# A change to a kernel

A Trainium2 kernel in raw Bass. Each change is traced through the code before it is run; then its result is given, and at the end why.

## The inputs

From the reference program:

~~~python
D_MODEL = 1024
BATCH = 1
SEQ = 512
DEPTH = 2
N_MEM = 256
HEAD_DIM = 64
N_MEM_HEADS = 4
MEM_WIDTH = N_MEM_HEADS * HEAD_DIM
CONV_WIDTH = D_MODEL - MEM_WIDTH
CONV_K = 3
N_Q_HEADS = CONV_WIDTH // HEAD_DIM
N_KV_HEADS = 4
GROUP = N_Q_HEADS // N_KV_HEADS
Q_WIDTH = N_Q_HEADS * HEAD_DIM
KV_WIDTH = N_KV_HEADS * HEAD_DIM
A_PROJ = 3 * CONV_WIDTH + MEM_WIDTH
B_PROJ = Q_WIDTH + MEM_WIDTH
WINDOW = 128
BLOCK = 128
REL_BUCKETS = 32
REL_MAX_DIST = 128
D_FF = ((8 * D_MODEL + 3 * 256 - 1) // (3 * 256)) * 256
N_A = DEPTH // 2
N_B = DEPTH - N_A
EPS = 1e-5
DEPTH_2 = 1
NSA_HEADS = 8
NSA_KV_GROUPS = 2
NSA_HEAD_DIM = 64
NSA_WIDTH = NSA_HEADS * NSA_HEAD_DIM
NSA_KV_WIDTH = NSA_KV_GROUPS * NSA_HEAD_DIM
CMP_LEN = 32
CMP_STRIDE = 16
CMP_HIDDEN = 256
SEL_BLOCK = 64
SEL_TOPN = 16
WINDOW_2 = 512
Q_BLOCK = 128
ROPE_THETA = 500000.0
ROPE_DIM = NSA_HEAD_DIM // 4
RET_HEADS = 4
RET_QK_DIM = 128
RET_V_DIM = 256
RET_QK_WIDTH = RET_HEADS * RET_QK_DIM
RET_CHUNK = 128
def setup_inputs(seed=0):
    out = dict(first_inputs(seed))
    for name, value in second_inputs(seed + 1).items():
        if name != "x":
            out[name + "_2"] = value
    return out
def setup_inputs(seed=0):
    import zlib
    import numpy as np
    out = dict(_drawn_inputs(seed))
    spreads = {}
    factors = {'kv_norm': 4.045,
     'b_sinks': 6.336,
     'mem_norm': 7.334,
     'b_nsa_gate_2': 8.0,
     'cmp_pe_k_2': 64.0,
     'cmp_pe_v_2': 8.0}
    for name, (base, spread) in spreads.items():
        noise = np.random.default_rng([zlib.crc32(name.encode()), seed]).standard_normal(out[name].shape)
        drawn = base * np.exp(spread * noise) if base else spread * noise
        out[name] = __import__('jax').numpy.asarray(drawn.astype(out[name].dtype))
    for name, factor in factors.items():
        out[name] = (out[name] * factor).astype(out[name].dtype)
    return out
~~~

## The kernel

This version passes the check below. Parts that the changes do not touch are left out, as marked.

~~~python
import math
import concourse.bass as bass
import numpy as np
from concourse import mybir
F32 = mybir.dt.float32
R32 = mybir.dt.float32r
BF16 = mybir.dt.bfloat16
ACT = mybir.ActivationFunctionType
ALU = mybir.AluOpType
AX = mybir.AxisListType
P = 128
S = 512
D = 1024
KT = D // P
NMEM = 256
HD = 64
FF = 2816
FT = FF // P
HALF = FT // 2
TB = S // P
CT = 6
RAW = 4
SLOT = HALF * P
SCALE = HD ** -0.5
EPS_A = 1e-5
EPS_B = 1e-6
MASKED = -1.0e30
GROUP = 3
NREL = 383
(G_MEM, G_MIX0, G_FFN0, G_KV, G_MIX1, G_FFN1, G_FINAL, G_PRE) = range(8)
N_QM0 = 0
N_CONV0 = 2
N_MEMKV = 5
N_CONV = 13
N_OUT0 = 28
N_FFN0 = 36
N_DOWN0 = 80
N_QM1 = 96
N_KV0 = 98
N_Q0 = 100
N_KV1 = 103
N_Q1 = 105
N_OUT1 = 108
N_OUT2 = 116
N_FFN1 = 124
N_DOWN1 = 168
N_SECOND = 184
N_GATE = 194
N_RET = 195
N_ZN = 211
N_MA = 215
N_ZR = 231
N_MB = 239
N_FIN = 255
N_END = 263
B_MA = N_MA - N_SECOND - 1
V_MIX0, V_MEM, V_FFN0, V_MIX1, V_FFN1, V_LAST, V_PRE = range(7)
SQUARES = 9
FIRST_TILES = [6, 7, 0, 1, 2]
LATE_TILES = [3, 4, 5]
NCMP = 31
CLEN = 32
CSTRIDE = 16
GH = 4
RH = 4
RDV = 256
EMPTY = -1.0e29
TINY = float(np.finfo(np.float32).tiny)
def out_index(n):
    return n if n <= N_DOWN0 else n - 8 if n <= N_DOWN1 else n - 16
def build(nc, a, out):
    K1 = 1024
    ROW = 2 * K1
    base = (nc.sbuf_base + 31) // 32 * 32
    limit = nc.sbuf_base + 212800
    lead = [base]
    main = [(base + ROW - 1) // ROW * ROW]
    first_row = main[0]
    g0 = (limit - 2 * FT * ROW) // ROW * ROW
    rest = [g0 + 2 * FT * ROW]
    def at(name, shape, dtype, offset):
        return nc.alloc_sbuf_tensor_at(name, shape, dtype, offset=offset)
    def sb(region, name, shape, dtype=F32):
        size = int(np.prod(shape[1:])) * (2 if dtype == BF16 else 4)
        t = at(name, shape, dtype, region[0])
        region[0] += (size + 31) // 32 * 32
        return t
    x = sb(main, "x", [P, KT, S])
    a_hi = sb(main, "a_hi", [P, KT, S], R32)
    a_lo = sb(main, "a_lo", [P, KT, S], R32)
    raw = sb(main, "raw", [P, RAW, SLOT])
    w_hi = sb(main, "w_hi", [P, 2, SLOT], R32)
    w_lo = sb(main, "w_lo", [P, 2, SLOT], R32)
    tmp_at = main[0]
    tmp = sb(main, "tmp", [P, 4, S])
    rstd = sb(main, "rstd", [P, S])
    diag_at = main[0]
    diag = sb(main, "diag", [P, TB, P])
    acc = sb(main, "acc", [P, S])
    mk1_at = main[0]
    mk1 = sb(main, "mk1", [P, 2, NMEM])
    mv1 = sb(main, "mv1", [P, 2, NMEM])
    acc2 = sb(main, "acc2", [P, S])
    perm = sb(main, "perm", [P, 2, P])
    w2 = sb(main, "w2", [P, 2, 2, HD])
    ident = sb(main, "ident", [P, P])
    masks = sb(main, "masks", [P, 2 * P + TB * NCMP], BF16)
    vc = sb(main, "vc", [NCMP, 2, HD])
    ones = sb(lead, "ones", [P, P])
    gate_n = sb(lead, "gate_n", [P, TB, 24])
    hid = sb(lead, "hid", [P, 2, 2, 2 * NCMP])
    gains = sb(rest, "gains", [P, 8, KT])
# ... lines 113 to 149 left out
    table = at("table", [12, NREL], F32, g0 + 84 * K1)
    rb = at("rb", [33, 12], F32, g0 + 86 * K1)
    onehot = at("onehot", [33, NREL], F32, g0 + 86 * K1 + 256)
# ... lines 153 to 163 left out
    bias = at("bias", [P, 12, 256], F32, g0 + 74 * K1)
# ... lines 165 to 193 left out
    on = at("on", [P, TB, RDV], F32, g0 + 32 * K1)
# ... lines 195 to 261 left out
    post_rs = sem("post_rs")
    fin_scaled = sem("fin_scaled")
    out_dve = sem("out_dve")
    out_pool = sem("out_pool")
    table_mm = sem("table_mm")
    table_ready = sem("table_ready")
    table_out = sem("table_out")
    sinks_ready = sem("sinks_ready")
    bias_in = sem("bias_in")
    kv_hi_ready = sem("kv_hi_ready")
    kv_lo_ready = sem("kv_lo_ready")
    v_turned = sem("v_turned")
    vn_ready = sem("vn_ready")
    sw_scores = sem("sw_scores")
    sw_max = sem("sw_max")
    sw_sink = sem("sw_sink")
    sw_exp = sem("sw_exp")
    sw_den = sem("sw_den")
    sw_probs = sem("sw_probs")
    sw_turned = sem("sw_turned")
    sw_pT = sem("sw_pT")
    sw_pv = sem("sw_pv")
    ys_hi_ready = sem("ys_hi_ready")
    ys_lo_ready = sem("ys_lo_ready")
    out_done = sem("out_done")
    sq2_ready = sem("sq2_ready")
    acc2_ready = sem("acc2_ready")
    gain_ready = sem("gain_ready")
    pre_step = sem("pre_step")
    small2_in = sem("small2_in")
    rope_in = sem("rope_in")
    w1k_in = sem("w1k_in")
    w1v_in = sem("w1v_in")
    rope_mm = sem("rope_mm")
    rope_cos = sem("rope_cos")
    rope_sin = sem("rope_sin")
    rope_ready = sem("rope_ready")
    turn_mm = sem("turn_mm")
    turn_ready = sem("turn_ready")
    windows_ready = sem("windows_ready")
    cmp_hidden = sem("cmp_hidden")
    cmp_gelu = sem("cmp_gelu")
    cmp_turned = sem("cmp_turned")
    cmp_hid = sem("cmp_hid")
    cmp_mm = sem("cmp_mm")
    kc_clear = sem("kc_clear")
    cmp_ready = sem("cmp_ready")
    x1_ready = sem("x1_ready")
    gate_sig = sem("gate_sig")
    gate_mm = sem("gate_mm")
    gate_ready = sem("gate_ready")
    cm_scores = sem("cm_scores")
    cm_step = sem("cm_step")
    cm_exp = sem("cm_exp")
    cm_probs = sem("cm_probs")
    cm_turned = sem("cm_turned")
    cm_pT = sem("cm_pT")
    ns_scores = sem("ns_scores")
    ns_max = sem("ns_max")
    ns_exp = sem("ns_exp")
    ns_den = sem("ns_den")
    ns_probs_d = sem("ns_probs_d")
    ns_probs_a = sem("ns_probs_a")
    ns_turned = sem("ns_turned")
    ns_pTd = sem("ns_pTd")
    ns_pTa = sem("ns_pTa")
    ns_pv = sem("ns_pv")
    oa_ready = sem("oa_ready")
    decay_in = sem("decay_in")
    rt_scores = sem("rt_scores")
    rt_att = sem("rt_att")
    rt_out = sem("rt_out")
    rt_stats = sem("rt_stats")
    rt_var = sem("rt_var")
    rt_pow = sem("rt_pow")
    rt_norm = sem("rt_norm")
    rt_turned = sem("rt_turned")
    rt_ob0 = sem("rt_ob0")
    rt_ob1 = sem("rt_ob1")
    gated = sem("gated")
# ... lines 342 to 348 stand in the diff
        keys = 256 if b else P
        return hp, b, keys, (b - 1) * P if b else 0
    NSW = 8
    MEM_LAG = (3, 2)
    MEM_AT = ({N_CONV + 3: 0, N_CONV + 9: 1}, {N_QM1 + 3: 0, N_QM1 + 5: 1})
    SW_AT = {N_KV1 + u if u < TB else N_OUT1 + u - TB: u for u in range(NSW)}
    mem_out_bank = (2, 1)
    def late_width(n):
        return len(FIRST_TILES) * P if N_OUT1 <= n < N_OUT2 else len(LATE_TILES) * P if N_OUT2 <= n < N_FFN1 else KT * P
    NS = 16
    NS_FIRST, RT_FIRST = N_RET, N_ZN + 2
    def ns_unit(u):
        return u // 4, u % 4 // 2, u % 2, (u // 4 + 1) * P
    def short(n):
        return N_MA <= n < N_ZR and (n - N_MA) % 2 == 1
    def width(n):
        return 24 * KT if n == N_GATE else GH * P if N_MA <= n < N_ZR and (n - N_MA) % 2 else KT * P
    ROPE = {N_SECOND: (0, kcr[:]), **{N_SECOND + 4 + t: (0, qn[:, t, :]) for t in range(GH)},
            N_SECOND + 8: (0, ks[:]), N_SECOND + 9: (0, kw[:])}
    for h in range(RH):
        ROPE[N_RET + 4 * h] = (1, qr[:, h, :])
        ROPE[N_RET + 4 * h + 1] = (1, kr[:, h, :])
    TURN = {N_SECOND + 2: vs[:], N_SECOND + 3: vw[:]}
    for f in range(2 * RH):
        TURN[N_RET + 4 * (f // 2) + 2 + f % 2] = vr[:, :, f * P:(f + 1) * P]
    ROPES, TURNS = sorted(ROPE), sorted(TURN)
    def turn_step(n):
        return N_SECOND + 4 if n == N_SECOND else N_SECOND + 5 if n == N_SECOND + 2 else n + 2
    def handled(n):
        return [m for m in ROPES + TURNS if turn_step(m) == n]
    def on_tensor(n):
        return [m for m in handled(n) if m in TURN or ROPE[m][0] == 0]
    def turn_bank(n):
        return 7 if n >= N_RET else 5 + n % 2
    def strip_of(n):
        return tmp[:, n % 4, :] if n < N_RET else t2[:, n % 2, :]
    def turned_before(n):
        order = [m for t in range(N_SECOND, N_END) for m in handled(t)]
        i = order.index(n)
        return sum(m in ROPE for m in order[:i]), sum(m in TURN for m in order[:i])
    def read_of(n):
        r, t = turned_before(n)
        return r + (n in ROPE), t + (n in TURN)
    def gated_index(n):
        if n < N_MA:
            return n - N_ZN
        if n < N_ZR:
            return 4 + (n - N_MA) // 2
        return 12 + n - N_ZR if n < N_MB else 20 + (n - N_MB) // 2
    def out_bank(n):
        return n % 2 if n < N_OUT2 else (1, 4)[n % 2]
    def bank_of(n):
        if n >= N_SECOND:
            if n < N_GATE:
                return n % 4
            return 0 if n < RT_FIRST + 6 else n % 2
        if n < N_CONV:
            return n % 6
        if n < N_QM1:
            return n % 2
        if n < N_QM1 + 4:
            return (0, 1, 6, 1)[n - N_QM1]
        return 4 if n >= N_OUT1 + 5 and n % 2 else 0
    with nc.Block() as block:
        @block.sync
        def _(sp):
            def load(n, slot, src, w):
                sp.wait_ge(w_lo_ready, n - (RAW - 1))
                sp.dma_start(raw[:, slot, 0:w], src).then_inc(raw_in[slot], 16)
            mid = KT * P // 2
            sp.dma_start(raw[:, 0, 0:mid], a["w8"][0][:, 0:mid]).then_inc(first_in, 16)
            for j in (1, 3):
                sp.dma_start(x[:, 2 * j:2 * j + 2, :], a["xT"][:, 2 * j:2 * j + 2, :]).then_inc(x_in[j], 16)
                if j == 1:
                    sp.dma_start(raw[:, 0, mid:KT * P], a["w8"][0][:, mid:KT * P]).then_inc(raw_in[0], 16)
            for n in range(1, RAW):
                sp.dma_start(raw[:, n, 0:KT * P], a["w8"][n]).then_inc(raw_in[n], 16)
            sp.dma_start(ident[:], a["ident"]).then_inc(const_in, 16)
            sp.dma_start(conv_w[:], a["conv_w"]).then_inc(const_in, 16)
            sp.dma_start(memx[:], a["memT"]).then_inc(mem_in, 16)
# ... lines 429 to 482 left out
        def _(pool):
# ... lines 484 to 536 left out
            for i, n in enumerate(m for t in range(N_SECOND, N_END) for m in handled(t) if m in ROPE):
                kind, dst = ROPE[n]
                pool.wait_ge(rope_in, 16 * 2)
                pool.wait_ge(lin_read, out_index(n) + 1)
                pool.tensor_tensor(dst, strip_of(n), (rope_n, rope_r)[kind][:, 0, :], ALU.mult)\
# ... lines 542 to 544 left out
                turned = rot_r[:, i % 2, :] if kind else strip_of(n)
# ... lines 546 to 563 left out
        def _(act):
# ... lines 565 to 583 left out
            def operand(k, g):
                act.activation(a_hi[:, k, :], x[:, k, :], ACT.Copy, scale=gains[:, g, bass.ds(k, 1)])\
# ... lines 586 to 589 left out
            def residual(k, q, v, g, slot, first=False):
# ... lines 591 to 594 left out
                if v == V_LAST:
                    if not first:
                        act.wait_ge(acc2_ready, k)
                    act.activation(sq2[:, slot, :], x[:, k, :], ACT.Square,
                                   scale=gains[:, G_FINAL, bass.ds(k, 1)]).then_inc(sq2_ready, 1)
                if not isinstance(k, int):
                    operand(k, g)
            def mem_exps(layer, t):
                w, pm = 2 * layer + t, (pm0, pm1)[layer]
                if w:
                    act.wait_ge(mem_turned, 4 * w)
                for r in range(2):
                    act.wait_ge(mem_max, 2 * w + r + 1)
                    for b in range(TB):
                        act.activation(pm[:, r, b, :],
                                       ps[:, 2 + 2 * r + b // 2, b % 2 * NMEM:(b % 2 + 1) * NMEM],
                                       ACT.Exp, bias=nmx[:, r, b:b + 1],
                                       accum_out=den[:, r, b:b + 1]).then_inc(mem_exp, 1)
            def mem_evac(layer, t, r):
                w, pT = 2 * layer + t, (pmT0, pmT1)[layer]
                act.wait_ge(mem_turned, 4 * w + 2 * r + 2)
                if w:
                    act.wait_ge(mem_pv, w)
                act.activation(pT[:, r, 1, :], ps[:, 7, :], ACT.Copy).then_inc(mem_pT1, 1)
            def mem_out(layer, t):
                act.wait_ge(mem_pv, 2 * layer + t + 1)
                dst = ym_hi[:, t, :] if layer else y_hi[:, CT + t, :]
                act.activation(dst, ps[:, mem_out_bank[layer], :], ACT.Copy).then_inc(ym_hi_ready, 1)
            act.wait_ge(ones_ready, 1)
            act.activation(half[:], ones[:, 0:TB], ACT.Copy, scale=-0.5).then_inc(half_ready, 1)
            mid = KT * P // 2
            act.wait_ge(first_in, 16)
            act.activation(w_hi[:, 0, 0:mid], raw[:, 0, 0:mid], ACT.Copy).then_inc(first_hi, 1)
            act.wait_ge(gains_in, 16)
            for k in range(KT):
                act.wait_ge(x_in[k // 2], 16)
                operand(k, G_MIX0)
                if k == 1:
                    act.wait_ge(raw_in[0], 16)
                    act.activation(w_hi[:, 0, mid:KT * P], raw[:, 0, mid:KT * P], ACT.Copy)\
                        .then_inc(w_hi_ready, 1)
                if k == 5:
                    split(1, KT * P)
            for k in range(KT):
                square(V_MIX0, k, k % 2, x[:, k, :], first=k < 2)
                if k == 3:
                    split(2, KT * P)
            def l0_strip(n):
                if N_CONV0 <= n < N_MEMKV:
                    return "ucb"[n - N_CONV0], 0
                if n >= N_CONV:
                    return "ucb"[(n - N_CONV) % 3], 1 + (n - N_CONV) // 3
                return "q" if n < N_CONV0 else "m", 0
            def conv_out(i):
                act.wait_ge(conv_step, 5 * i + 5)
                act.activation(y_hi[:, i, :], y_s[:], ACT.Copy).then_inc(yc_hi_ready, 1)
            for n in range(N_QM0, N_OUT0 + 1):
                kind, i = l0_strip(n - 1) if n else ("", 0)
                if n - MEM_LAG[0] in MEM_AT[0]:
                    mem_evac(0, MEM_AT[0][n - MEM_LAG[0]], 0)
                if n >= 2:
                    split(n + 1, KT * P)
                if n - MEM_LAG[0] in MEM_AT[0]:
                    mem_evac(0, MEM_AT[0][n - MEM_LAG[0]], 1)
                if kind == "b":
                    conv_out(i)
                if n in (1, 2):
                    act.wait_ge(mem_in, 16)
                    for k in range((n - 1) * KT // 2, n * KT // 2):
                        act.activation(mem_hi[:, k, :], memx[:, k, :], ACT.Copy,
                                       scale=gains[:, G_MEM, k:k + 1]).then_inc(mem_hi_ready, 1)
                if n == 4:
                    act.wait_ge(table_mm, 1)
                    act.activation(table[:], ps[0:12, 6, 0:NREL], ACT.Copy, scale=-1.0).then_inc(table_ready, 1)
                    act.wait_ge(small_in, 16 * 4)
                    act.activation(sinks[:], sinks[:], ACT.Copy, scale=-1.0).then_inc(sinks_ready, 1)
                if n == 4:
                    spread(V_MIX0, rstd[:])
                if n in (4, 5, 6, 7):
                    for k in range(2 * n - 8, 2 * n - 6):
                        square(V_MEM, k, k % 2, memx[:, k, :], NMEM, first=k < 2)
                if n == 9:
                    spread(V_MEM, rmem[:], NMEM)
                if n in MEM_AT[0]:
                    mem_exps(0, MEM_AT[0][n])
# ... lines 680 to 686 stand in the diff
                    residual(n - 1 - n0, out_index(n - 1), v, g, (n - 1 - n0) % 2, first=n - 1 - n0 < 2)
            def ffn(layer, n0, v, q0, r0):
                def body(i, first=False, last=False):
                    for j in range(2):
                        n = i * 4 + (n0 + 2 * j)
                        q = i * 4 + (q0 + 2 * j)
                        p = i * 2 + (FT * layer + j)
                        w = SLOT if last and j else KT * P
                        count = (i + (r0 + 1 + j)) * 16
                        m = i * 2 + j
                        if first and j == 0:
                            split(n + 2, w, 0, 2, count)
                            spread(v, rstd[:])
                        act.wait_ge(lin_read, q + 1)
                        act.activation(tmp[:, 2 * j, :], tmp[:, 2 * j, :], ACT.Silu).then_inc(silu_ready, 1)
                        if not (first and j == 0):
                            split(n + 2, w, 0, (2 * j + 2) % 4, count)
                        act.wait_ge(gu_ready, p + 1)
                        act.activation(g_hi[:, m, :], tmp[:, 2 * j + 1, :], ACT.Copy).then_inc(g_hi_ready, 1)
                        split(n + 3, w, 1, (2 * j + 3) % 4, count)
                body(0, first=True)
                with act.Fori(1, FT // 2 - 1, 1) as i:
                    body(i)
                body(FT // 2 - 1, last=True)
            def down(n0, q0, v, g, r0):
                def body(i, first=False, last=False):
                    for j in range(2):
                        n = i * 4 + (n0 + 2 * j)
                        w = KT * P if last and j else SLOT
                        count = (i + (r0 + 1 + (1 if j else 0))) * 16
                        split(n + 2, w, 0, (2 * j + 2) % 4, count)
                        residual(i * 2 + j, i * 2 + (q0 + j), v, g, j, first=first)
                        split(n + 3, w, 1, (2 * j + 3) % 4, count)
                body(0, first=True)
                with act.Fori(1, KT // 2 - 1, 1) as i:
                    body(i)
                body(KT // 2 - 1, last=True)
            out_phase(N_OUT0, V_FFN0, G_FFN0)
            ffn(0, N_FFN0, V_FFN0, out_index(N_FFN0), N_FFN0 // RAW)
            down(N_DOWN0, N_DOWN0, V_MIX1, G_MIX1, N_DOWN0 // RAW)
# ... lines 727 to 733 stand in the diff
                    .then_inc(kv_hi_ready, 1)
            def sw_exps(u, s):
                keys = sw_unit(u)[2]
                for g in range(GROUP):
                    act.wait_ge(sw_max, GROUP * (2 * u + s) + g + 1)
                    act.wait_ge(sw_sink, u + 1)
                    e = e_sw[:, u % 2, s, g, 0:1 + keys]
                    act.activation(e, e, ACT.Exp, bias=nmx[:, s, g:g + 1], scale=-1.0,
                                   accum_out=den[:, s, g:g + 1]).then_inc(sw_exp, 1)
            def sw_evac(u, s):
                act.wait_ge(sw_turned, 2 * u + s + 1)
                if u:
                    act.wait_ge(sw_pv, u)
                tiles = sw_unit(u)[2] // P
                act.activation(pT_sw[s][:, 0:tiles, :], ps[:, 6:6 + tiles, 0:GROUP * P], ACT.Copy)\
                    .then_inc(sw_pT, 1)
            def sw_out(u):
                hp, b, _, _ = sw_unit(u)
                act.wait_ge(sw_pv, u + 1)
                act.activation(y_hi[:, GROUP * hp:GROUP * hp + GROUP, b * P:(b + 1) * P],
                               ps[:, 1, 0:GROUP * P].rearrange("p (g t) -> p g t", g=GROUP),
                               ACT.Copy).then_inc(ys_hi_ready, 1)
            for n in range(N_QM1, N_OUT2 + 1):
                if n - 2 in MEM_AT[1]:
                    mem_evac(1, MEM_AT[1][n - 2], 0)
                if n - 1 in SW_AT:
                    sw_evac(SW_AT[n - 1], 0)
                if n > N_QM1:
                    split(n + 1, late_width(n + 1))
                if n == N_QM1 + 2:
                    spread(V_MIX1, rstd[:])
                if n - 2 in MEM_AT[1]:
                    mem_evac(1, MEM_AT[1][n - 2], 1)
                if n - 1 in SW_AT:
                    sw_evac(SW_AT[n - 1], 1)
                if n in MEM_AT[1]:
                    mem_exps(1, MEM_AT[1][n])
                if n in SW_AT:
                    for s in range(2):
                        sw_exps(SW_AT[n], s)
                if n - 2 in MEM_AT[1]:
                    mem_out(1, MEM_AT[1][n - 2])
                if n - 1 in SW_AT:
                    sw_out(SW_AT[n - 1])
            out_phase(N_OUT2, V_FFN1, G_FFN1)
            ffn(1, N_FFN1, V_FFN1, out_index(N_FFN1), N_FFN1 // RAW)
            act.wait_ge(gain_ready, 1)
            down(N_DOWN1, out_index(N_DOWN1), V_LAST, G_PRE, N_DOWN1 // RAW)
            act.wait_ge(lin_read, out_index(N_SECOND))
            act.dma_start(rope_n[:], a["rope"][0]).then_inc(rope_in, 16)
            act.dma_start(rope_r[:], a["rope"][1]).then_inc(rope_in, 16)
            def ns_exps(u):
                b, jp, br, keys = ns_unit(u)
                act.wait_ge(ns_max, u + 1)
                if u >= 2:
                    act.wait_ge(ns_turned, GH * (u - 1))
                for j in range(GH):
                    act.activation(p_n[:, u % 2, j, 0:keys], ps[:, 2 + j, 0:keys], ACT.Exp,
                                   bias=nmx[:, u % 2, j:j + 1], accum_out=den[:, u % 2, j:j + 1])\
                        .then_inc(ns_exp, 1)
            def ns_normalise(u):
                keys = ns_unit(u)[3]
                act.wait_ge(ns_den, 2 * u + 2)
                act.wait_ge(ns_exp, GH * u + GH)
                for j in (2, 3):
                    act.activation(p_n[:, u % 2, j, 0:keys], p_n[:, u % 2, j, 0:keys], ACT.Copy,
                                   scale=den[:, u % 2, j:j + 1]).then_inc(ns_probs_a, 1)
            def ns_evac(u, js):
                b, jp, br, keys = ns_unit(u)
                if u:
                    act.wait_ge(ns_pv, u)
                for j in js:
                    act.wait_ge(ns_turned, GH * u + j + 1)
                    act.activation(pT_n[:, 0:b + 1, j * P:(j + 1) * P],
                                   ps[:, 6 + j % 2, 0:keys].rearrange("p (c t) -> p c t", t=P), ACT.Copy)\
                        .then_inc(ns_pTa, 1)
            def ns_out(u):
                b, jp, br, keys = ns_unit(u)
                if jp and br:
                    act.wait_ge(ns_pv, u + 1)
                    act.activation(oa[:, :, b * P:(b + 1) * P],
# ... lines 815 to 845 left out
            for n in range(N_SECOND, N_END):
# ... lines 847 to 867 left out
                if n == N_SECOND + 8:
                    act.wait_ge(cmp_hidden, 1)
                    for i in range(2):
                        rows = slice(HD * i, HD * i + 2 * NCMP)
                        act.activation(hidT[:, i, :], ps[rows, 4, 0:256], ACT.Gelu_apprx_tanh)\
                            .then_inc(cmp_gelu, 1)
                if n == N_RET:
                    act.wait_ge(small2_in, 16 * 5)
                    act.wait_ge(lin_read, out_index(N_GATE) + 1)
                    act.activation(tmp[0:24, 2, :], tmp[0:24, 2, :], ACT.Sigmoid, bias=gate_b[:])\
# ... lines 878 to 896 left out
        def _(dve):
# ... lines 898 to 903 left out
            def operand(k, g, count):
                dve.wait_ge(a_hi_ready, count)
                dve.scalar_tensor_tensor(a_lo[:, k, :], x[:, k, :], gains[:, g, bass.ds(k, 1)],
# ... lines 907 to 912 left out
            def diagonal(v, tiles=TB, rs=rs):
                dve.wait_ge(norm_pow, v + 1)
                dve.tensor_tensor(diag[:, 0:tiles, :],
                                  ident[:].unsqueeze(1).to_broadcast([P, tiles, P]),
                                  rs[:, 0:tiles].unsqueeze(2).to_broadcast([P, tiles, P]), ALU.mult)\
# ... lines 918 to 937 left out
            def mem_normalise(layer, t, r):
# ... lines 939 to 942 left out
                dve.tensor_tensor(pm[:, r], pm[:, r], den[:, r, :].unsqueeze(2).to_broadcast([P, TB, NMEM]),
# ... lines 944 to 1042 left out
                if n == 8:
                    variance(V_MEM, EPS_A, 2)
                    diagonal(V_MEM, 2)
                if N_MEMKV + 6 <= n <= N_MEMKV + 9:
                    mv_evac(n - N_MEMKV - 6)
                if n in MEM_AT[0]:
                    for r in range(2):
                        mem_maxima(0, MEM_AT[0][n], r)
                if n - 1 in MEM_AT[0]:
                    for r in range(2):
                        mem_normalise(0, MEM_AT[0][n - 1], r)
                if n - MEM_LAG[0] in MEM_AT[0]:
                    mem_out(0, MEM_AT[0][n - MEM_LAG[0]])
            def out_phase(n0, g, count):
                for m in range(KT):
                    residual(m, n0 + m, out_bank(n0 + m))
                    operand(m, g, count + m + 1)
                    split(n0 + m + 2, late_width(n0 + m + 2))
            def ffn(layer, n0, v, q0):
                def body(i, first=False, last=False):
                    for j in range(2):
                        n = i * 4 + (n0 + 2 * j)
                        q = i * 4 + (q0 + 2 * j)
                        p = i * 2 + (FT * layer + j)
                        w = SLOT if last and j else KT * P
                        if first and j == 0:
                            diagonal(v)
                            split(n + 2, w, 0, 2)
                            dve.wait_ge(rstd_ready, v + 1)
                        scaled(n, 2 * j, tmp[:, 2 * j, :])
                        if not (first and j == 0):
                            split(n + 2, w, 0, (2 * j + 2) % 4)
                        scaled(n + 1, 2 * j + 1, tmp[:, 2 * j + 1, :])
                        dve.wait_ge(silu_ready, p + 1)
                        dve.wait_ge(lin_read, q + 2)
                        dve.tensor_tensor(tmp[:, 2 * j + 1, :], tmp[:, 2 * j, :], tmp[:, 2 * j + 1, :],
                                          ALU.mult).then_inc(gu_ready, 1)
                        dve.wait_ge(g_hi_ready, p + 1)
                        m = i * 2 + j
                        dve.tensor_tensor(g_lo[:, m, :], tmp[:, 2 * j + 1, :],
                                          g_hi[:, m, :].bitcast(F32), ALU.subtract)\
                            .then_inc(g_lo_ready, 1)
                        split(n + 3, w, 1, (2 * j + 3) % 4)
                variance(v, EPS_A)
                body(0, first=True)
                with dve.Fori(1, FT // 2 - 1, 1) as i:
                    body(i)
                body(FT // 2 - 1, last=True)
            def down(n0, g, count):
                def body(i, last=False):
                    for j in range(2):
                        n = i * 4 + (n0 + 2 * j)
                        m = i * 2 + j
                        w = KT * P if last and j else SLOT
                        split(n + 2, w, 0, (2 * j + 2) % 4)
                        residual(m, n + 1, j)
                        operand(m, g, i * 2 + (count + j + 1))
                        split(n + 3, w, 1, (2 * j + 3) % 4)
                with dve.Fori(0, KT // 2 - 1, 1) as i:
                    body(i)
                body(KT // 2 - 1, last=True)
            out_phase(N_OUT0, G_FFN0, KT)
            dve.wait_ge(table_out, 16)
            dve.tensor_tensor(gains[:, G_PRE, :], gains[:, G_PRE, :], gains[:, G_FINAL, :], ALU.mult)\
                .then_inc(gain_ready, 1)
            ffn(0, N_FFN0, V_FFN0, out_index(N_FFN0))
            down(N_DOWN0, G_MIX1, 2 * KT)
            for k in range(KT):
                dve.wait_ge(kv_hi_ready, k + 1)
                dve.scalar_tensor_tensor(kv_lo[:, k, :], x[:, k, :], gains[:, G_KV, k:k + 1],
                                         kv_hi[:, k, :].bitcast(F32), ALU.mult, ALU.subtract)\
                    .then_inc(kv_lo_ready, 1)
            def sw_maxima(u, s):
                hp, b, keys, _ = sw_unit(u)
                h = 2 * hp + s
                dve.wait_ge(sw_scores, u + 1)
                if u >= 2:
                    dve.wait_ge(sw_turned, 2 * u - 2)
                elif u:
                    dve.wait_ge(mem_pv, 4)
                else:
                    dve.wait_ge(mem_turned, 16)
                if u == 0:
                    dve.wait_ge(bias_in, 16)
                    dve.wait_ge(sinks_ready, 1)
                for g in range(GROUP):
                    head = GROUP * h + g
                    dve.tensor_tensor_reduce(e_sw[:, u % 2, s, g, 1:1 + keys],
                                             ps[:, 2 + 2 * s + g // 2, g % 2 * 256:g % 2 * 256 + keys],
                                             bias[:, head, 256 - keys:256], 1.0, sinks[:, head:head + 1],
                                             ALU.add, ALU.min, nmx[:, s, g:g + 1]).then_inc(sw_max, 1)
            def sw_normalise(u, s):
                keys = sw_unit(u)[2]
                dve.wait_ge(sw_exp, GROUP * (2 * u + s + 1))
                dve.reciprocal(den[:, s, 0:GROUP], den[:, s, 0:GROUP]).then_inc(sw_den, 1)
                dve.wait_ge(sw_den, 2 * u + s + 1)
                e = e_sw[:, u % 2, s, :, 1:1 + keys]
                dve.tensor_tensor(e, e, den[:, s, 0:GROUP].unsqueeze(2).to_broadcast([P, GROUP, keys]), ALU.mult)\
                    .then_inc(sw_probs, 1)
            def sw_out(u):
                hp, b, _, _ = sw_unit(u)
                dve.wait_ge(ys_hi_ready, u + 1)
                dve.tensor_tensor(y_lo[:, GROUP * hp:GROUP * hp + GROUP, b * P:(b + 1) * P],
                                  ps[:, 1, 0:GROUP * P].rearrange("p (g t) -> p g t", g=GROUP),
                                  y_hi[:, GROUP * hp:GROUP * hp + GROUP, b * P:(b + 1) * P].bitcast(F32),
                                  ALU.subtract).then_inc(ys_lo_ready, 1)
            def l1_epilogue(n):
                bank = bank_of(n)
                if n < N_KV0:
                    scaled(n, bank, qm1[:, n - N_QM1, :], SCALE)
                elif n in (N_KV0, N_KV1):
                    scaled(n, bank, kT[:, int(n == N_KV1), :])
                elif n in (N_KV0 + 1, N_KV1 + 1):
                    if n > N_KV1:
                        dve.wait_ge(v_turned, 1)
                    scaled(n, bank, vT[:])
                elif n < N_OUT1:
                    scaled(n, bank, qT[:, n - N_Q0 if n < N_KV1 else GROUP + n - N_Q1, :], -SCALE)
                else:
                    residual(n - N_OUT1, n, bank)
            for n in range(N_QM1, N_OUT2 + 1):
                if n == N_QM1 + 2:
                    diagonal(V_MIX1)
                    split(n + 1, KT * P)
                    dve.wait_ge(rstd_ready, V_MIX1 + 1)
                    l1_epilogue(N_QM1)
                if n >= N_QM1 + 2 and n - 1 not in SW_AT:
                    l1_epilogue(n - 1)
                if n in (N_Q0 + 2, N_OUT1):
                    t = int(n == N_OUT1)
                    dve.wait_ge(v_turned, t + 1)
                    dve.tensor_copy(vn[:, :, t * P:(t + 1) * P],
                                    ps[:, 7, :].rearrange("p (b f) -> p b f", b=TB)).then_inc(vn_ready, 1)
                if n - 1 in MEM_AT[1]:
                    for r in range(2):
                        mem_normalise(1, MEM_AT[1][n - 1], r)
                if n in SW_AT:
                    split(n + 1, late_width(n + 1))
                for half in range(2):
                    if n - 2 in MEM_AT[1]:
                        mem_evac(1, MEM_AT[1][n - 2], half)
                    if n in MEM_AT[1]:
                        mem_maxima(1, MEM_AT[1][n], half)
                    if n in SW_AT:
                        sw_maxima(SW_AT[n], half)
                if n > N_QM1 and n != N_QM1 + 2 and n not in SW_AT:
                    split(n + 1, late_width(n + 1))
                if n == N_QM1 + 1:
                    variance(V_MIX1, EPS_A)
                if n in SW_AT:
                    sw_normalise(SW_AT[n], 0)
                    l1_epilogue(n)
                    sw_normalise(SW_AT[n], 1)
                if n - 2 in MEM_AT[1]:
                    mem_out(1, MEM_AT[1][n - 2])
                if n - 1 in SW_AT:
                    sw_out(SW_AT[n - 1])
            for m in range(KT):
                residual(m, N_OUT2 + m, out_bank(N_OUT2 + m))
                if m:
                    operand(m - 1, G_FFN1, 3 * KT + m)
                split(N_OUT2 + m + 2, late_width(N_OUT2 + m + 2))
            operand(KT - 1, G_FFN1, 4 * KT)
            ffn(1, N_FFN1, V_FFN1, out_index(N_FFN1))
            dve.wait_ge(gain_ready, 1)
            down(N_DOWN1, G_PRE, 4 * KT)
            def rotate(n):
                kind, i = ROPE[n][0], turned_before(n)[0]
                dve.wait_ge(rope_in, 16 * 2)
                if kind:
# ... lines 1213 to 1221 left out
                dve.tensor_tensor(strip_of(n), ps[:, turn_bank(n), :], (rope_n, rope_r)[kind][:, 1, :],
# ... lines 1223 to 1227 left out
            def windows_of(i):
# ... lines 1229 to 1233 left out
                for g in range(2):
                    for odd in range(2):
                        of, to = slice(HD * g, HD * g + HD), slice(HD * odd, HD * odd + HD)
                        src = (kcr, vcr)[i][of].rearrange("p (c l o) -> p l c o", l=CSTRIDE // 2, o=2)
                        for w in range(2):
                            ls = slice(CSTRIDE // 2 * w, CSTRIDE // 2 * (w + 1))
                            place = pe2[of, i, odd, ls].unsqueeze(2).to_broadcast([HD, CSTRIDE // 2, NCMP])
# ... lines 1241 to 1243 left out
            def cmp_maxima():
# ... lines 1245 to 1252 left out
                for h, bank in enumerate((1, 7)):
                    s = ps[:, bank, 0:16 * NCMP].rearrange("p (k c) -> p k c", c=NCMP)
                    dve.tensor_tensor(p_c[:, h].rearrange("p k g c -> p (k g) c"), s,
                                      nm[:, h].unsqueeze(2).to_broadcast([P, 16, NCMP]), ALU.add)\
                        .then_inc(cm_step, 1)
            def cmp_normalise():
# ... lines 1259 to 1271 left out
                dve.tensor_tensor(p, p, d32[:].unsqueeze(2).to_broadcast([P, 32, NCMP]), ALU.mult)\
# ... lines 1273 to 1278 left out
            def ns_normalise(u):
# ... lines 1280 to 1289 left out
                dve.tensor_tensor(p_n[:, u % 2, 0:2, 0:keys], p_n[:, u % 2, 0:2, 0:keys],
                                  den[:, u % 2, 0:2].unsqueeze(2).to_broadcast([P, 2, keys]), ALU.mult)\
# ... lines 1292 to 1388 left out
            for n in range(N_SECOND, N_END):
# ... lines 1390 to 1450 left out
                if n == N_GATE:
                    dve.wait_ge(cmp_mm, 1)
                    dve.wait_ge(kc_clear, 1)
                    for g in range(2):
                        rows = slice(HD * g, HD * g + HD)
                        dve.tensor_copy(kc[rows, g * NCMP:(g + 1) * NCMP], ps[rows, 4, 256:256 + NCMP])\
# ... lines 1457 to 1494 left out
        def _(pe):
            def strip(n, hi, lo, bank, kt=KT, k0=0, cols=S, slot=None, start=True, stop=True,
                      ready=None, rows=P, late=None,
# ... lines 1498 to 1503 left out
                o = ps[0:rows, bank, 0:cols]
# ... lines 1505 to 1507 left out
                for at, k in enumerate(order):
# ... lines 1509 to 1514 left out
                    wh = w_hi[:, slot, k * rows:(k + 1) * rows]
                    wl = w_lo[:, slot, k * rows:(k + 1) * rows]
# ... lines 1517 to 1535 left out
            def mem_scores_of(layer, t):
# ... lines 1537 to 1545 left out
                for b in range(TB):
                    for r in range(2):
                        rows = slice(HD * r, HD * r + HD)
                        ins = pe.matmul(ps[:, 2 + 2 * r + b // 2, b % 2 * NMEM:(b % 2 + 1) * NMEM],
                                        q[rows, t, b * P:(b + 1) * P], mk[rows, t, :], start=True, stop=True)
# ... lines 1551 to 1582 left out
            for n in range(N_QM0, N_OUT0):
                if n == 4:
                    pe.wait_ge(small_in, 16 * 4)
                    pe.matmul(ps[0:12, 6, 0:NREL], rb[:], onehot[:], start=True, stop=True)\
# ... lines 1587 to 1662 left out
            def sw_scores_of(u):
# ... lines 1664 to 1669 left out
                for g in range(GROUP):
                    for s in range(2):
                        rows = slice(HD * s, HD * s + HD)
                        ins = pe.matmul(ps[:, 2 + 2 * s + g // 2, g % 2 * 256:g % 2 * 256 + keys],
                                        qT[rows, GROUP * hp + g, b * P:(b + 1) * P], kT[rows, hp, k0:k0 + keys],
# ... lines 1675 to 1809 left out
            def cmp_scores():
# ... lines 1811 to 1813 left out
                for h, bank in enumerate((1, 7)):
                    pe.matmul(ps[:, bank, 0:16 * NCMP].rearrange("p (b k c) -> p b k c", b=2, k=8), ident_b,
                              mask_c[:, 2 * h:2 * h + 2, :].unsqueeze(2).to_broadcast([P, 2, 8, NCMP]),
# ... lines 1817 to 1942 left out
            for n in range(N_SECOND, N_END):
# ... lines 1944 to 2025 left out
                else:
                    strip(n, a_hi, a_lo, bank_of(n), ready=(a_lo_ready, 4 * KT) if n == N_SECOND else None,
                          rows=24 if n == N_GATE else P,
# ... lines 2029 to 2036 left out
def relative_onehot():
    exact, count, far = 16, 32, 128
    dist = np.arange(2 * P - 1, 2 * P - 1 - NREL, -1)
# ... lines 2040 to 2043 left out
    out = np.zeros((33, NREL), np.float32)
# ... lines 2045 to 2082 left out
def kernel(**inputs):
# ... lines 2084 to 2087 left out
    order = head_order()
# ... lines 2089 to 2144 left out
    aps = {k: nc.dram_tensor(k, v.shape, mybir.dt.from_np(v.dtype), kind="ExternalInput").ap()
           for k, v in arrays.items()}
    out = nc.dram_tensor("out", (S, D), F32, kind="ExternalOutput").ap()
# ... lines 2148 to 2151 left out
~~~

## The check

Each version is built for the chip and then run in the instruction-level simulator with its race detector on. The run must end, and the outputs must be finite and agree with the reference within bounds. A version can fail by a data race, a semaphore race, a deadlock, NaN or inf, wrong values, a read of memory that it has not written, or a refusal by the build. The simulator fills memory that was never written with NaN and refuses most reads of bytes that still belong to an earlier tile.

## Change 1, to the kernel above

~~~diff
--- before.py
+++ after.py
@@ -342,7 +342,7 @@
     prod_ready = sem("prod_ready")
     zh_ready = sem("zh_ready")
     zl_ready = sem("zl_ready")
-    scratch = nc.dram_tensor("rel_scratch", (12, P, NREL), F32, kind="Internal").ap()
+    scratch = nc.dram_tensor("rel_scratch", (12, NREL), F32, kind="Internal").ap()
     stat_bank = 7
     def sw_unit(u):
         hp, b = u // TB, u % TB
@@ -680,7 +680,7 @@
                 if n - MEM_LAG[0] in MEM_AT[0]:
                     mem_out(0, MEM_AT[0][n - MEM_LAG[0]])
             act.wait_ge(table_ready, 1)
-            act.dma_start(scratch, table[:].unsqueeze(1).to_broadcast([12, P, NREL])).then_inc(table_out, 16)
+            act.dma_start(scratch, table[:]).then_inc(table_out, 16)
             def out_phase(n0, v, g):
                 for n in range(n0 + 1, n0 + KT + 1):
                     split(n + 1, late_width(n + 1))
@@ -727,7 +727,7 @@
             act.wait_ge(lin_read, out_index(N_QM1))
             act.wait_ge(table_out, 16)
             rows = bass.AP(tensor=scratch.tensor, offset=scratch.offset + P - 1,
-                           ap=[[NREL - 1, P], [P * NREL, 12], [1, 256]])
+                           ap=[[-1, P], [NREL, 12], [1, 256]])
             act.dma_start(bias[:], rows).then_inc(bias_in, 16)
             for k in range(KT):
                 act.activation(kv_hi[:, k, :], x[:, k, :], ACT.Copy, scale=gains[:, G_KV, k:k + 1])\
~~~

### Trace

1. Hunks in order.
 - The DRAM tensor `rel_scratch` shrinks from (12, 128, 383) to (12, 383) F32.
 - The ScalarE-queue store to `scratch` drops its broadcast over 128 copies and keeps `.then_inc(table_out, 16)`.
 - The load pattern changes from `[[NREL - 1, P], [P * NREL, 12], [1, 256]]` to `[[-1, P], [NREL, 12], [1, 256]]`. Its offset stays at P - 1 = 127, and `bias_in` and `bias` are untouched.

2. Old addressing. Partition p, head h, column j read 127 + 382p + 49024h + j. With rows of 383, that is row p of head h at column 127 - p + j, since 382p = 383p - p. All 128 rows of a head are copies of `table[h]`, so the value is table[h, 127 - p + j].

3. New addressing. The element is 127 - p + 383h + j, which is row h, column 127 - p + j.
 - p=0, h=0, j=0 gives 127.
 - p=64, h=5, j=100 gives 63 + 1915 + 100 = 2078, which is 5*383 + 163, column 163; the old column was 127 - 64 + 100 = 163.
 - p=127, h=11, j=255 gives 4213 + 255 = 4468, column 255.
 The values are the same everywhere, so the bias is bit for bit the earlier one.

4. Does any element leave the tensor or cross into a neighbouring head? The lowest column is 127 - 127 + 0 = 0 and the highest is 127 - 0 + 255 = 382 = NREL - 1. The lowest flat index is 0 and the highest is 383*11 + 382 = 4595, where the size is 12*383 = 4596. Both ends are exactly inside, and no row boundary is crossed.

5. Store shape. `table` is allocated as `[12, NREL]`, and `scratch` is now (12, 383), so both sides are 12 by 383 F32. Every one of the 4596 elements is written once, so the load finds nothing unwritten. Source partitions come from dim 0 in single-row steps. The slowest dim is 12, so 12 engines carry data. The Trainium skill's DMA page states that on HWDGE the sequencer adds the remaining 16 - k increments itself, so only the full 16 means landed; the target is 16.

6. Store to load ordering through DRAM. Both are issued from ScalarE's queue, and queue order alone would not order them. The line `act.wait_ge(table_out, 16)` stands directly before the load. It waits for the full count of the single store that increments `table_out`, so all 12 engines' data has landed. Could another increment meet it? The printed lines have only this one, and DVE's `dve.wait_ge(table_out, 16)` merely waits on it. The semaphore reasoning is unchanged.

7. Producer of the store. `table` is written by ScalarE at n == 4 with `.then_inc(table_ready, 1)`, and the store follows `act.wait_ge(table_ready, 1)`. The store reads the same 1532 bytes on 12 partitions. Whoever reuses that SBUF later is guarded by `table_out`, whose meaning as a completion of the read survives.

8. Load destination. `bias` is [128, 12, 256] at g0 + 74 K1, 12288 bytes per partition, ending at g0 + 86 K1. It overlaps `table` (from 84 K1), already so before. The load comes after the completed store, which was the reader of `table`. The wait `act.wait_ge(lin_read, out_index(N_QM1))` is kept for other users of the region. The reader `sw_maxima` waits `bias_in` at 16.

9. Is the load legal as a DMA? The partition dim of the SBUF side is dim 0, and the DRAM side has no partition rule. The innermost run is contiguous, 256 floats or 1 KiB, so there are 128*12 = 1536 runs, 96 per engine over 16 engines, far below 65,535. Rows overlap in the source, which is a permitted repeat in a source; the destination names each element once.

10. Does a step of -1 on the DRAM side break anything? The step is on the outermost dim, so each descriptor only starts 4 bytes lower than the previous partition's. F32 alignment holds, as every offset is a whole element. The Trainium skill does not say whether a DMA pattern may have a negative step, in either direction. Nothing printed forbids it, and a signed step is ordinary address arithmetic. This leaves a residual risk in the builder or in the simulator's bounds accounting.

11. Weighing. Values, bounds and shapes agree, and the ordering waits remain. The riskiest new access is the load with `[-1, P]`. Its start at P - 1 keeps it inside the tensor, and `act.wait_ge(table_out, 16)` orders it after the store. The forecast is a pass, with a build refusal of the negative step as the main alternative.

Verdict before the run: it passes the check (chance of passing: 77 in 100).

### Result

The version was refused by the build.

~~~text
ValueError: I-1450: neuron-cc cannot compile the DMA traced at kernel.py:731. Its source access pattern on rel_scratch is [[-1, 128], [383, 12], [1, 256]] ([step, count] in elements, after Bass reshaped it to match the other side), starting at element 127. Dim 0 has a step of -1, and only a later dim may step backwards through DRAM. Issue one DMA for each step of dim 0, or copy in forward order and reorder afterwards (a matmul with a flipped identity reverses the partitions of finite values).
  line 2149, in kernel: r = run_bass_kernel_spmd(nc, [arrays], core_ids=[0])
~~~

## Trying a fix

The message refuses the load `act.dma_start(bias[:], rows)` at line 731. Its source pattern is [[-1, 128], [383, 12], [1, 256]] from element 127: with P = 128 and NREL = 383, that is the changed `ap=[[-1, P], [NREL, 12], [1, 256]]` at offset P - 1. The former step NREL - 1 moved one row down and one column left, so it was positive; with a single row per head the same shift became -1 on dim 0, where the builder forbids it. A repair must supply start 127 - p for partition p without a backward dim 0. The partitions of `bias` must stay in dim 0, so the head dim cannot be moved in front. One DMA per partition keeps the small scratch, as the message suggests; the `bias_in` wait must then count all 128.

~~~diff
--- before.py
+++ after.py
@@ -727,7 +727,8 @@
             act.wait_ge(lin_read, out_index(N_QM1))
             act.wait_ge(table_out, 16)
-            rows = bass.AP(tensor=scratch.tensor, offset=scratch.offset + P - 1,
-                           ap=[[-1, P], [NREL, 12], [1, 256]])
-            act.dma_start(bias[:], rows).then_inc(bias_in, 16)
+            for row in range(P):
+                src = bass.AP(tensor=scratch.tensor, offset=scratch.offset + P - 1 - row,
+                              ap=[[NREL, 1], [NREL, 12], [1, 256]])
+                act.dma_start(bias[row:row + 1, :, :], src).then_inc(bias_in, 16)
             for k in range(KT):
                 act.activation(kv_hi[:, k, :], x[:, k, :], ACT.Copy, scale=gains[:, G_KV, k:k + 1])\
@@ -1124,5 +1125,5 @@
                     dve.wait_ge(mem_turned, 16)
                 if u == 0:
-                    dve.wait_ge(bias_in, 16)
+                    dve.wait_ge(bias_in, 16 * P)
                     dve.wait_ge(sinks_ready, 1)
                 for g in range(GROUP):
~~~

Every source step is now positive, and starts 127 down to 0 keep each load inside 4596 elements. Each partition of `bias` is written once, with the old values. The wait for 16 * 128 = 2048 needs every increment of every load, so overlapping completions cannot satisfy it early. New risks are the 128 queued DMAs, a limit on the semaphore value and a left-out waiter on `bias_in`. They weigh less than the cured refusal, so a pass is likely. Chance of passing: 82 in 100.

The patched version passed the check.

The run confirms that 128 loads with forward steps build, and that the `bias_in` wait for 2048 passes the check; the patched version was not run on a chip. The patch cures the fault: no source pattern steps backwards, and the small scratch and single store stay. It gives up the single load, which becomes 128 loads on ScalarE's queue. The two hunks were run together, so neither is proven alone.

## Why change 1 failed

The deciding rule comes from the build's message: dim 0 of a DMA's DRAM access pattern may not step backwards; only a later dim may. Bounds and values do not enter into it. Before the change the repeated rows protected the load: a step of `NREL - 1` gave the same skew while moving forward through DRAM.

On a chip. The build refuses this version, so no program exists and nothing reaches a chip.

The trace in hindsight. Step 10 is the wrong one. It asked the right question about the `-1` step, but then leaned on "a signed step is ordinary address arithmetic". That took it as likely that the builder accepts any signed step, with no line behind it, and left the builder only as a residual risk. The printed code held a hint: the removed `[[NREL - 1, P], [P * NREL, 12], [1, 256]]` pays for 128 copies of each head's 383-float row, and what it gains is a positive step. That detour suggests a restriction, but does not prove it; the rule itself stands only in the message. Step 11 ranked the refusal as the main alternative yet gave the pass the weight.

Step 7 says whoever reuses the bytes of `table` is guarded by `table_out`; only DVE's and ScalarE's waits on it are printed, so that is wider than shown. The other counts hold: the addresses in steps 2 to 4, and 1536 runs at 96 per engine in step 9.

To carry over. When a DMA's DRAM access pattern has a negative step, check which dim carries it: the build refuses a backward step in dim 0 of a DMA's DRAM pattern, even where every address is in bounds.
